# A change to a kernel

A Trainium2 kernel in Tile. Each change is traced through the code before it is run; then its result is given, and at the end why.

## The inputs

From the reference program:

~~~python
D_MODEL = 1024
BATCH = 1
SEQ = 512
DEPTH = 2
DEC_BATCH = 8
DEC_SEQ = 4
PAST_LEN = 4096
PAGE_SIZE = 128
N_MIXERS = 2
POOL_WINDOWS = (2, 4, 8, 16)
POOL_GROUPS = len(POOL_WINDOWS)
POOL_GROUP_DIM = D_MODEL // POOL_GROUPS
POOL_CTX = max(POOL_WINDOWS) - 1
N_HEADS = 8
HEAD_K = 128
HEAD_V = D_MODEL // N_HEADS
F_DIM = N_HEADS * HEAD_K
V_DIM = N_HEADS * HEAD_V
GLA_CHUNK = 64
D_FF = 2816
CONV_W = 3
N_POOL = (DEPTH + 1) // 2
N_HGRN = DEPTH // 2
EPS = 1e-6
kernel_name = "hybrid_pool_hgrn2_convffn_step"
_drawn_inputs = setup_inputs
def setup_inputs(seed: int = 0) -> dict:
    key = jax.random.key(seed)
    ks = jax.random.split(key, 24)
    f32 = jnp.float32
    nrm = lambda k, shape, s: jax.random.normal(k, shape, f32) * s
    return {
        "x_prompt": nrm(ks[0], (BATCH, SEQ, D_MODEL), 1.0),
        "x_sample": nrm(ks[1], (DEC_BATCH, DEC_SEQ, D_MODEL), 1.0),
        "state_pool": nrm(ks[2], (N_POOL, DEC_BATCH, POOL_CTX, D_MODEL), 1.0),
        "state_hgrn": nrm(ks[3], (N_HGRN, DEC_BATCH, N_HEADS, HEAD_K, HEAD_V), 0.5),
        "state_ffn_conv": nrm(ks[4], (DEPTH, DEC_BATCH, CONV_W - 1, 2 * D_FF), 1.0),
        "norm_mix_pre": 1.0 + nrm(ks[5], (DEPTH, D_MODEL), 0.05),
        "norm_mix_post": 1.0 + nrm(ks[6], (DEPTH, D_MODEL), 0.05),
        "norm_ffn_pre": 1.0 + nrm(ks[7], (DEPTH, D_MODEL), 0.05),
        "norm_ffn_post": 1.0 + nrm(ks[8], (DEPTH, D_MODEL), 0.05),
        "pool_w": nrm(ks[9], (N_POOL, POOL_GROUPS, POOL_GROUP_DIM, POOL_GROUP_DIM), POOL_GROUP_DIM ** -0.5),
        "pool_scale": 1.0 + nrm(ks[10], (N_POOL, D_MODEL), 0.1),
        "hgrn_w_in": nrm(ks[11], (N_HGRN, D_MODEL, 2 * F_DIM + 2 * V_DIM), D_MODEL ** -0.5),
        "hgrn_lb_logits": nrm(ks[12], (DEPTH, F_DIM), 0.5),
        "hgrn_gnorm": 1.0 + nrm(ks[13], (N_HGRN, HEAD_V), 0.05),
        "hgrn_w_out": nrm(ks[14], (N_HGRN, V_DIM, D_MODEL), V_DIM ** -0.5),
        "ffn_w_up": nrm(ks[15], (DEPTH, D_MODEL, 2 * D_FF), D_MODEL ** -0.5),
        "ffn_conv_w": nrm(ks[16], (DEPTH, CONV_W, 2 * D_FF), 0.5),
        "ffn_conv_b": nrm(ks[17], (DEPTH, 2 * D_FF), 0.02),
        "ffn_w_down": nrm(ks[18], (DEPTH, D_FF, D_MODEL), D_FF ** -0.5),
    }
def setup_inputs(seed=0):
    import zlib
    import numpy as np
    out = dict(_drawn_inputs(seed))
    spreads = {}
    factors = {}
    for name, (base, spread) in spreads.items():
        noise = np.random.default_rng([zlib.crc32(name.encode()), seed]).standard_normal(out[name].shape)
        drawn = base * np.exp(spread * noise) if base else spread * noise
        out[name] = __import__('jax').numpy.asarray(drawn.astype(out[name].dtype))
    for name, factor in factors.items():
        out[name] = (out[name] * factor).astype(out[name].dtype)
    return out
~~~

## The kernel

This version passes the check below. Parts that the changes do not touch are left out, as marked.

~~~python
from contextlib import ExitStack
import numpy as np
import concourse.bacc as _bacc
import concourse.bass as bass
import concourse.tile as _tile
from concourse import mybir as _mybir
from concourse._compat import with_exitstack
from concourse.bass_utils import run_bass_kernel_spmd
F32 = _mybir.dt.float32
F32R = _mybir.dt.float32r
I32 = _mybir.dt.int32
AF = _mybir.ActivationFunctionType
ALU = _mybir.AluOpType
P = 128
D = 1024
KT = 8
SEQ = 512
NB = 8
NL = 4
NS = NB * NL
TOK = SEQ + NS
HP = SEQ // 2
HS = NS // 2
HT = HP + HS
WIN = (2, 4, 8, 16)
CTX = 15
FF = 2816
NPAIR = FF // P
NH = 8
EPS = 1e-6
PARTS = (8, 7, 7)
LEVELS = (1, 2, 4, 8, 16, 32, 64)
BANDW = tuple(P + w - 1 for w in WIN)
BOFF = tuple(sum(BANDW[:i]) for i in range(4))
BTOT = sum(BANDW)
UW = 2 + SEQ + NB * 6
GRP_D = 4
GRP_U = 6
RS_SEED, RS_S = 1595561600.0, 0.99995631
RS_A, RS_C = -3.180956322605204, 2.9610539841936094
RS_B, RS_D = -0.6773422020261817, 0.9603053427686068
O_MPRE, O_MPOST, O_FPRE, O_FPOST = 0, 16, 32, 48
O_PSC, O_LB, O_GN = 64, 72, 88
O_CW, O_CB = 89, 89 + 264
NPAR = O_CB + 88
C_ID, C_ONE, C_SB, C_MASK, C_BM = 0, 128, 256, 256 + 192, 256 + 192 + 448
NCST = C_BM + NB
class Plan:
    def __init__(self, tc):
        self.tc, self.ops, self.acc, self.tiles, self.tags = tc, [], {}, {}, {}
    def engine(self, name, eng):
        plan = self
        class Engine:
            def __getattr__(self, op):
                return lambda *a, **k: plan.record(name, getattr(eng, op), op, a, k)
        return Engine()
    @staticmethod
    def area(ap):
        if not hasattr(ap, "tensor"):
            ap = ap[tuple(slice(None) for _ in ap.shape)]
        t, (ps, pn), free = ap.tensor, ap.ap[0], ap.ap[1:]
        lo = ap.offset % ps
        hi = lo + sum((n - 1) * st for st, n in free) + 1
        return t, ap.offset // ps, ap.offset // ps + pn, lo, hi
    def hold(self, ap):
        t, p0, p1, lo, hi = self.area(ap)
        w = max(h[0] for h in self.acc[t.name] if h[1] and h[5] < hi and lo < h[6])
        self.held = set(self.ops[w][5])
    held = set()
    def record(self, eng, fn, name, args, kw):
        i = len(self.ops)
        outs = [args[0]] + [kw[k] for k in ("accum_out",) if k in kw]
        ins = [a for a in list(args[1:]) + [v for k, v in kw.items() if k != "accum_out"] if hasattr(a, "shape")]
        preds, slots, firsts = self.held, [], set()
        self.held = set()
        for w, ap in [(False, a) for a in ins] + [(True, a) for a in outs]:
            if not hasattr(ap, "tensor") and not hasattr(ap, "tag"):
                continue
            if str(getattr(ap, "space", "")).endswith(bass.MemoryType.DRAM):
                continue
            t, p0, p1, lo, hi = self.area(ap)
            psum = str(ap.space).endswith(bass.MemoryType.PSUM)
            key = t.name
            if key not in self.tiles:
                self.tiles[key] = [t.tag, []]
                bufs = t.bufs or t.tag_meta.bufs
                self.tags.setdefault(t.tag, [bufs, []])[1].append(key)
                slots.append(key)
            tl = self.tiles[key][1]
            if tl and tl[0] != i:
                firsts.add(tl[0])
            if not tl or tl[-1] != i:
                tl.append(i)
            hist = self.acc.setdefault(key, [])
            keep = []
            for h in hist:
                j, hw, he, q0, q1, l0, h0 = h
                over = q0 < p1 and p0 < q1 and l0 < hi and lo < h0
                bank = psum and he != eng and l0 // 512 <= (hi - 1) // 512 and lo // 512 <= (h0 - 1) // 512
                if j != i and ((over and (w or hw)) or bank):
                    preds.add(j)
                if not (w and j != i and p0 <= q0 and q1 <= p1 and lo <= l0 and h0 <= hi and not psum):
                    keep.append(h)
            keep.append((i, w, eng, p0, p1, lo, hi))
            self.acc[key] = keep[-400:] if psum else keep
        firsts -= preds
        preds |= firsts
        self.ops.append([eng, fn, name, args, kw, preds, slots, self.cost(eng, name, args, kw), firsts])
    @staticmethod
    def cost(eng, name, args, kw):
        out = args[0]
        n = 1
        for v in out.shape[1:]:
            n *= v
        if eng == "PE":
            f32 = str(args[1].dtype).endswith("float32")
            m = 1
            for v in args[1].shape[1:]:
                m *= v
            if name == "transpose":
                return 0.113
            return max(4 * n, 4 * min(m, 128)) / 2400 + 0.008 if f32 else n / 2400 + 0.003
        if name == "dma_start":
            return 0.475 if eng == "SP" else 1.0
        if eng == "ACT":
            return 0.1 + n / 1200 + (0.05 if "scale" in kw else 0)
        if eng == "DVE":
            return 0.065 + n / (1550 if name == "tensor_scalar" else 960) + (0.06 if name.startswith("scalar_t") else 0)
        return 0.05 + n / 400
    def emit(self):
        ops, inf = self.ops, float("inf")
        n = len(ops)
        lat = {}
        names = ("PE", "DVE", "ACT", "POOL", "SP")
        for a in names:
            for b in names:
                lat[a, b] = 0.0 if a == b == "PE" else 0.13 if a == b else 0.18
        extra = [[] for _ in range(n)]
        for bufs, keys in self.tags.values():
            for q in range(bufs, len(keys)):
                extra[self.tiles[keys[q]][1][0]] += self.tiles[keys[q - bufs]][1]
        dma = lambda o: 2.0 + int(np.prod(o[3][0].shape)) * 4 / 359e3
        dur = [o[7] + (dma(o) if o[2] == "dma_start" else 0) for o in ops]
        tail = [0.0] * n
        nextpe = None
        for i in range(n - 1, -1, -1):
            o = ops[i]
            tail[i] += dur[i]
            if o[0] == "PE":
                if nextpe is not None:
                    tail[i] = max(tail[i], dur[i] + tail[nextpe])
                nextpe = i
            for j in set(o[5]) | {e for e in extra[i] if e < i}:
                tail[j] = max(tail[j], tail[i] + lat[ops[j][0], o[0]])
        succ = [[] for _ in range(n)]
        miss = [0] * n
        for i, o in enumerate(ops):
            miss[i] = len(o[5])
            for j in o[5]:
                succ[j].append(i)
        free = {e: 0.0 for e in names}
        dma_free = 0.0
        est = [0.0] * n
        ready = {e: [i for i in range(n) if ops[i][0] == e and not miss[i]] for e in names}
        end = [0.0] * n
        left = {k: len(v[1]) for k, v in self.tiles.items()}
        head = {t: list(v[1]) for t, v in self.tags.items()}
        open_at = {t: [0.0] * v[0] for t, v in self.tags.items()}
        order = []
        def slot_time(i):
            at = 0.0
            need = {}
            for k in ops[i][6]:
                t = self.tiles[k][0]
                c = need.get(t, 0)
                keys = head[t]
                free_n = len(open_at[t])
                if free_n <= c:
                    return inf
                if keys[c] != k and not k.startswith("pr"):
                    ahead = keys[0:keys.index(k)]
                    if t.startswith("t_"):
                        if free_n < 7 or len(ahead) > 60:
                            return inf
                    elif free_n < c + 2 or sum(not a.startswith("pr") for a in ahead) > c:
                        return inf
                at = max(at, sorted(open_at[t])[c])
                need[t] = c + 1
            return at
        for _ in range(n):
            best = None
            for e in names:
                if not ready[e]:
                    continue
                cand = []
                lo = inf
                for i in ready[e]:
                    s = slot_time(i) if ops[i][6] else 0.0
                    if s == inf:
                        continue
                    a = max(est[i], s, free[e])
                    cand.append((a, i))
                    lo = min(lo, a)
                if lo == inf:
                    continue
                if best is None or lo < best[0]:
                    best = (lo, e, cand)
            if best is None:
                for e in names:
                    for i in ready[e]:
                        print("BLK", e, i, ops[i][2], [(k, head[self.tiles[k][0]][:3], len(open_at[self.tiles[k][0]])) for k in ops[i][6]])
            assert best is not None, "no slot"
            lo, e, cand = best
            i = max((c for c in cand if c[0] <= lo + 0.01), key=lambda c: (tail[c[1]], -c[1]))[1]
            at = max(c[0] for c in cand if c[1] == i)
            ready[e].remove(i)
            o = ops[i]
            for k in o[6]:
                t = self.tiles[k][0]
                open_at[t].remove(min(open_at[t]))
                head[t].remove(k)
            free[e] = at + o[7]
            if o[2] == "dma_start":
                st = max(at + o[7] + 0.65, dma_free)
                dma_free = st + dma(o) - 2.0
                end[i] = dma_free + 1.0
            else:
                end[i] = free[e]
            order.append((at, i))
            for j in succ[i]:
                miss[j] -= 1
                est[j] = max(est[j], end[i] + lat[e, ops[j][0]])
                if not miss[j]:
                    ready[ops[j][0]].append(j)
            for k in {x for x in self.uses(i)}:
                left[k] -= 1
                if not left[k]:
                    last = max(end[x] for x in self.tiles[k][1])
                    open_at[self.tiles[k][0]].append(last + 0.1)
        self.order = order
        self.tail, self.end = tail, end
        last, made = {}, {}
        self.made = made
        dep = _mybir.DependencyInfo(_mybir.DependencyClass.NoSync, _mybir.DependencyReason.DATA)
        nc = self.tc.nc
        with self.tc.manual_schedule(engines={e.engine for e in (nc.tensor, nc.vector, nc.scalar, nc.gpsimd, nc.sync)}):
            for _, i in sorted(order):
                o = ops[i]
                r = made[i] = o[1](*o[3], **o[4])
    def uses(self, i):
        if not hasattr(self, "use"):
            self.use = {}
            for k, (_, l) in self.tiles.items():
                for x in l:
                    self.use.setdefault(x, []).append(k)
        return self.use.get(i, [])
@with_exitstack
def trunk_step(ctx: ExitStack, tc: _tile.TileContext, xT, xp, xs, spool, s0, fctx, par, gb0, cst, bands,
               pw, wup, wdn, win, wout, yT, o_pp, o_ps, o_hp, o_hs, o_ff):
    nc = tc.nc
    plan = Plan(tc)
    PE, DVE, ACT, POOL, SP = (plan.engine(*e) for e in (
        ("PE", nc.tensor), ("DVE", nc.vector), ("ACT", nc.scalar), ("POOL", nc.gpsimd), ("SP", nc.sync)))
    one = ctx.enter_context(tc.tile_pool(name="one", bufs=1))
    big = ctx.enter_context(tc.tile_pool(name="big", bufs=1))
    tp = ctx.enter_context(tc.tile_pool(name="tp", bufs=24))
    wp = ctx.enter_context(tc.tile_pool(name="wp", bufs=3))
    rp = ctx.enter_context(tc.tile_pool(name="rp", bufs=2))
    sm = ctx.enter_context(tc.tile_pool(name="sm", bufs=4))
    psp = ctx.enter_context(tc.tile_pool(name="psp", bufs=2, space=bass.MemoryType.PSUM))
    pap = ctx.enter_context(tc.tile_pool(name="pap", bufs=4, space=bass.MemoryType.PSUM))
    def tt(shape=(P, TOK), dt=F32):
        return tp.tile(list(shape), dt, tag="t", name="t")
    def kslot(dt, shape=(P, 2, HT)):
        return tp.tile(list(shape), dt, tag="k", name="k", bufs=KT)
    def ps2():
        return psp.tile([P, 2, 512], F32, tag="ps", name="ps")
    def ps1():
        return pap.tile([P, 512], F32, tag="pa", name="pa")
    stream = []
    for gidx in range(4):
        stream.append((pw[gidx], 4))
    up_i, dn_i = {}, {}
    def add_ffn(li):
        p0 = 0
        for pi, n in enumerate(PARTS):
            for j in range(p0, p0 + n):
                up_i[li, j] = len(stream)
                stream.append((wup[li, j], KT))
                up_i[li, NPAIR + j] = len(stream)
                stream.append((wup[li, NPAIR + j], KT))
            for o in range(KT):
                dn_i[li, pi, o] = len(stream)
                stream.append((wdn[pi][li, o], n))
            p0 += n
    hin_i, hout_i = {}, {}
# ... lines 297 to 300 left out
    for h in range(NH):
        hgrn_order.append(("g", h))
    for kind, h in hgrn_order:
        hin_i[kind, h] = len(stream)
        stream.append((win["qfig".index(kind) * NH + h], KT))
    for o in range(KT):
        hout_i[o] = len(stream)
        stream.append((wout[o], KT))
    add_ffn(1)
    prepared = {}
    special = {}
    nxt = [0]
    def ensure(upto):
        while nxt[0] <= min(upto, len(stream) - 1):
# ... lines 315 to 317 left out
            raw = wp.tile([P, KT * P], F32, tag="raw", name="raw")
            SP.dma_start(raw[:, 0:kc * P], src)
            chunks = []
            for c0 in range(0, kc, 4):
                n = min(4, kc - c0) * P
                if i in special:
                    sp, q = special[i]
                    wh, wl = sp[q + len(chunks)], sp[q + 2 + len(chunks)]
                else:
                    wh = wp.tile([P, 4 * P], F32R, tag="wh", name="wh", bufs=10)
                    wl = wp.tile([P, 4 * P], F32R, tag="wl", name="wl", bufs=10)
                r = raw[:, c0 * P:c0 * P + n]
                ACT.activation(wh[:, 0:n], r, AF.Identity)
                DVE.tensor_tensor(wl[:, 0:n], r, wh[:, 0:n].bitcast(F32), op=ALU.subtract)
                chunks.append((wh, wl))
            prepared[i] = chunks
    def spare_slot(blocks, tag=None):
        if tag is None:
            sp = [kslot(F32R, (P, 4 * P)) for _ in range(8)]
        else:
            t = big.tile([P, 8, 4 * P], F32R, tag=tag, name="sp")
            sp = [t[:, q, :] for q in range(8)]
        for q, i in enumerate(blocks):
            special[i] = (sp, 4 * q)
    LOOK = 3
    def wsl(i, k):
        wh, wl = prepared[i][k // 4]
        s = slice((k % 4) * P, (k % 4 + 1) * P)
        return wh[:, s], wl[:, s]
    def mm3(o, i, k, rH, rL, hf, first, last):
        wh, wl = wsl(i, k)
        PE.matmul(o, wh, rH(k, hf), start=first, stop=False)
        PE.matmul(o, wh, rL(k, hf), start=False, stop=False)
        PE.matmul(o, wl, rH(k, hf), start=False, stop=last)
    def block(i, rH, rL, kc, tick=None):
        t = ps2()
        for k in range(kc):
            for hf in range(2):
                mm3(t[:, hf, 0:HT], i, k, rH, rL, hf, k == 0, k == kc - 1)
                if tick:
                    tick()
        return t
    def group(idx, rH, rL, kc, each, hook=None, hold=(0, 0), pair=0, wide=()):
        for hf in range(2):
            held = []
            os_ = {}
            step = 0
            runs = [range(pair)] if pair and hf == 0 else []
            runs += [[g] for g in range(pair if runs else 0, len(idx))]
            for run in runs:
                for g in run:
                    if hf == 0 and g in wide:
                        if g == wide[0] or wide.index(g) % 2 == 0:
                            two = ps2()
                        os_[g] = two[:, wide.index(g) % 2, 0:HT]
                    else:
                        os_[g] = ps1()[:, 0:HT]
                for k in range(kc):
                    for g in run:
                        mm3(os_[g], idx[g], k, rH, rL, hf, k == 0, k == kc - 1)
                        for act in (hook or {}).get((hf, step), ()):
                            act()
                        step += 1
                for g in run:
                    held.append((g, os_[g]))
                if run[-1] >= hold[hf]:
                    for a in held:
                        each(a[0], a[1], hf)
                    held = []
    prm = one.tile([P, NPAR], F32, name="prm")
    cs = one.tile([P, NCST], F32, name="cs")
    wz = tt((P, 256))
    hx = [tt((P, 512)) for _ in range(2)]
    hy = [tt((P, 512)) for _ in range(2)]
    gb = [tt((P, 512)) for _ in range(2)]
    htok = [[kslot(F32, (P, 512)) for _ in range(2)] for _ in range(4)]
    bf = tt((P, BTOT))
    br = tt((P, BTOT))
    DVE.memset(wz, 0.0)
    for q in range(2):
        DVE.memset(hx[q][32:64, :], 0.0)
        DVE.memset(hx[q][64:P, :], 0.0)
    def load_tok(j):
        for q in range(2):
            SP.dma_start(htok[j][q], xp[j * P:(j + 1) * P, q * 512:(q + 1) * 512])
    load_tok(0)
    SP.dma_start(bf, bands[0])
    load_tok(1)
    for q in range(2):
        for s in range(2):
            POOL.dma_start(hx[q][64 + 32 * s:80 + 32 * s, :], xs[s * 16:(s + 1) * 16, q * 512:(q + 1) * 512])
        POOL.dma_start(gb[q][64:128, :], gb0[:, q * 512:(q + 1) * 512])
    SP.dma_start(prm[:, 0:O_CW], par[:, 0:O_CW])
    SP.dma_start(br, bands[1])
    SP.dma_start(cs[:, 0:C_MASK], cst[:, 0:C_MASK])
    for q in range(2):
        POOL.dma_start(hx[q][0:60, :], spool[0:60, q * 512:(q + 1) * 512])
        POOL.dma_start(hy[q][0:60, :], spool[60:120, q * 512:(q + 1) * 512])
    load_tok(2)
    load_tok(3)
    x = one.tile([P, KT, TOK], F32, name="x")
    ident = cs[:, C_ID:C_ID + P]
    ones = cs[:, C_ONE:C_ONE + P]
    def pcol(off):
        return prm[:, off:off + 1]
    def v2(t):
        return t.rearrange("p (a c) -> p a c", a=2)
    def rstd_into(out, raw, scale, w, z, a, b):
        DVE.tensor_scalar(w, raw, scale * RS_S, EPS * RS_S, op0=ALU.mult, op1=ALU.add)
        DVE.tensor_scalar(z.bitcast(I32), w.bitcast(I32), -0.5, RS_SEED, op0=ALU.mult, op1=ALU.add)
        DVE.tensor_tensor(a, z, z, op=ALU.mult)
        DVE.tensor_tensor(a, a, w, op=ALU.mult)
        DVE.scalar_tensor_tensor(b, a, RS_A, a, op0=ALU.add, op1=ALU.mult)
        DVE.scalar_tensor_tensor(w, a, RS_B, a, op0=ALU.add, op1=ALU.mult)
        DVE.scalar_tensor_tensor(b, b, RS_C, z, op0=ALU.add, op1=ALU.mult)
        DVE.scalar_tensor_tensor(out, w, RS_D, b, op0=ALU.add, op1=ALU.mult)
    def col_rstd(acc_half):
        pz = pap.tile([P, 512], F32, tag="pa", name="pr")
        plan.hold(acc_half)
        DVE.memset(pz[:, 2:3], 1.0)
        for c, n in enumerate((P, P, HS)):
            PE.matmul(pz[0:n, c:c + 1], acc_half[:, c * P:c * P + n], ones[:, 0:1], start=True, stop=True)
        r, w, z, a, b = (sm.tile([P, 3], F32, tag=f"c{q}", name="c") for q in range(5))
        rstd_into(r, pz[:, 0:3], 1.0 / D, w, z, a, b)
# ... lines 442 to 446 left out
    def spread(dg, out_half):
        pb = pap.tile([P, 512], F32, tag="pa", name="pr")
        PE.matmul(pb[:, 0:HT], ones, dg, start=True, stop=True)
        ACT.activation(out_half, pb[:, 0:HT], AF.Identity)
    def tok_rstd(srcs, n, p0):
        sl = slice(p0, p0 + n)
        ss, r, w, z, a, b, s2 = (sm.tile([P, 1], F32, tag=f"q{q}", name="q") if q < 5 + len(srcs) else None
                                 for q in range(7))
        junk = tt((P, 512))
        for q, src in enumerate(srcs):
            ACT.activation(junk[sl, :], src, AF.Square, accum_out=(ss, s2)[q][sl, :])
        if len(srcs) == 2:
            DVE.tensor_tensor(ss[sl, :], ss[sl, :], s2[sl, :], op=ALU.add)
        rstd_into(r[sl, :], ss[sl, :], 1.0 / D, w[sl, :], z[sl, :], a[sl, :], b[sl, :])
        return r
    def tok_tile(j):
        r = tok_rstd(htok[j], P, 0)
        DVE.tensor_scalar(htok[j][0], htok[j][0], r[:, 0:1], None, op0=ALU.mult)
        DVE.tensor_scalar(htok[j][1], htok[j][1], r[:, 0:1], None, op0=ALU.mult)
    def tok_sample():
        sl = slice(64, 112)
        r = tok_rstd([hx[q][sl, :] for q in range(2)], 48, 64)
        for q in range(2):
            DVE.scalar_tensor_tensor(hx[q][sl, :], hx[q][sl, :], r[sl, 0:1], gb[q][sl, :], op0=ALU.mult,
                                     op1=ALU.mult)
    def pool_state():
        for q in range(2):
            lt = tt((P, 512))
            POOL.tensor_tensor(lt[96:128, :], htok[3][q][96:128, :], gb[q][96:128, :], op=ALU.mult)
            POOL.dma_start(o_pp[:, q * 512:(q + 1) * 512], lt[113:128, :])
            for s in range(2):
                plan.hold(R0[:, 0, :])
                POOL.dma_start(o_ps[4 * s:4 * s + 4, CTX - NL:CTX, q * 512:(q + 1) * 512],
                               hx[q][64 + 32 * s:80 + 32 * s, :])
        plan.hold(R0[:, 0, :])
        POOL.dma_start(o_ps[:, 0:CTX - NL, :], spool.rearrange("(b c) d -> b c d", c=CTX)[:, NL:CTX, :])
    xh = big.tile([P, KT, 2, HT], F32R, tag="P0", name="xh")
    xl = big.tile([P, KT, 2, HT], F32R, tag="P1", name="xl")
    def getx(t):
        if isinstance(t, list):
            return lambda k, hf: t[k][:, hf, :]
        return lambda k, hf: t[:, k, hf, :]
    class Residual:
        def __init__(self, mget, acc, gpost, gnext, oh=None, ol=None, rnext=None):
            self.a = (mget, acc, gpost, gnext, oh, ol)
            self.rnext = rnext
            self.accn = None if gnext is None else tt()
        def start_a(self, hf):
            self.dg = col_rstd(v2(self.a[1])[:, hf, :])
        def start_b(self, hf):
            mget, acc, gpost, gnext, oh, ol = self.a
            rpost = tt((P, HT))
            spread(self.dg, rpost)
            an = None if gnext is None else v2(self.accn)[:, hf, :]
            sqs = {}
            def low(k):
                xk = v2(x[:, k, :])[:, hf, :]
                DVE.scalar_tensor_tensor(getx(ol)(k, hf), xk, pcol(gnext + k), oh[:, k, hf, :].bitcast(F32),
                                         op0=ALU.mult, op1=ALU.subtract)
                if k:
                    POOL.tensor_tensor(an, an, sqs.pop(k), op=ALU.add)
            def upd(k):
                t = tt((P, HT))
                DVE.scalar_tensor_tensor(t, mget(k, hf), pcol(gpost + k), rpost, op0=ALU.mult, op1=ALU.mult)
                return t
            t = upd(0)
            for k in range(KT):
                xk = v2(x[:, k, :])[:, hf, :]
                tn = upd(k + 1) if k + 1 < KT else None
                (POOL if gnext is None and k % 2 else DVE).tensor_tensor(xk, xk, t, op=ALU.add)
                t = tn
                if gnext is None:
                    SP.dma_start(v2(yT[:, k, :])[:, hf, :], xk)
                    continue
                ACT.activation(oh[:, k, hf, :], xk, AF.Identity, scale=pcol(gnext + k))
                if k == 0:
                    ACT.activation(an, xk, AF.Square)
                else:
                    sqs[k] = tt((P, HT))
                    ACT.activation(sqs[k], xk, AF.Square)
                    low(k - 1)
            if gnext is not None:
                low(KT - 1)
        def end_a(self, hf):
            self.de = col_rstd(v2(self.accn)[:, hf, :])
        def end_b(self, hf):
            spread(self.de, self.rnext[:, hf, :])
        def hooks(self):
            return {(0, 0): [lambda: self.start_a(1), lambda: self.end_a(0)], (0, 3): [lambda: self.end_b(0)],
                    (0, 7): [lambda: self.start_b(1)],
                    (0, 11): [lambda: self.end_a(1)], (0, 27): [lambda: self.end_b(1)]}
    R0 = rp.tile([P, 2, HT], F32, tag="R", name="R0")
    bs = ps1()
    for _ in range(10):
        PE.matmul(bs[:, 256:512], wz[:, 0:P], wz, start=True, stop=True)
    bankA = [ps2(), ps2()]
    def region(bank):
        return lambda f: bank[f // 4][:, (f // 2) % 2, (f % 2) * HP:(f % 2 + 1) * HP]
    def bmat(j, w, a, b):
        t = bf if j == 0 else br
        return t[:, BOFF[w] + a:BOFF[w] + b]
    def lhs(j, f):
        return htok[j][f // 4][:, (f % 4) * P:(f % 4 + 1) * P]
    def band(j, reg):
        for f in range(KT):
            w = f // 2
            r = reg(f)
            n = BANDW[w]
            if j % 2 == 0:
                PE.matmul(r[:, 0:n], lhs(j, f), bmat(j, w, 0, n), start=(f % 2 == 0 and j == 0),
                          stop=False, skip_group_check=True)
            else:
                PE.matmul(r[:, P:2 * P], lhs(j, f), bmat(j, w, 0, P), start=False, stop=(f % 2 == 1),
                          skip_group_check=True)
    def spill():
        for f in range(KT):
            w = f // 2
            n = BANDW[w]
            PE.matmul(regB(f)[:, 0:n - P], lhs(1, f), bmat(1, w, P, n), start=(f % 2 == 0),
                      stop=False, skip_group_check=True)
    def samples():
        for f in range(KT):
            o = bs[:, f * 32:(f + 1) * 32]
            fs = slice((f % 4) * P, (f % 4 + 1) * P)
            w = C_SB + (f // 2) * 48
            PE.matmul(o, hx[f // 4][0:112, fs], cs[0:112, w:w + 32], start=True, stop=False,
                      skip_group_check=True)
            PE.matmul(o[:, 16:32], hy[f // 4][0:60, fs], cs[0:60, w + 32:w + 48], start=False, stop=True,
                      skip_group_check=True)
        bsv = bs[:, 0:256].rearrange("p (f s t) -> p f s t", f=KT, s=2)
        ACT.activation(xh[:, :, :, HP:HT], bsv, AF.Identity)
        DVE.tensor_tensor(xl[:, :, :, HP:HT], bsv, xh[:, :, :, HP:HT].bitcast(F32), op=ALU.subtract)
    def evac_p(src, f, hf):
        dst_h, dst_l = xh[:, f, hf, 0:HP], xl[:, f, hf, 0:HP]
        ACT.activation(dst_h, src, AF.Identity, scale=pcol(O_MPRE + f))
        DVE.scalar_tensor_tensor(dst_l, src, pcol(O_MPRE + f), dst_h.bitcast(F32), op0=ALU.mult,
                                 op1=ALU.subtract)
    def project(hf, os=range(KT)):
        for o in os:
            gi, oc = o // 2, o % 2
            wh, wl = prepared[gi][0]
            d = ps1()[:, 0:HT]
            for kk in range(2):
                s = slice(kk * 256 + oc * P, kk * 256 + (oc + 1) * P)
                k = 2 * gi + kk
                PE.matmul(d, wh[:, s], xh[:, k, hf, :], start=(kk == 0), stop=False)
                PE.matmul(d, wh[:, s], xl[:, k, hf, :], start=False, stop=False)
                PE.matmul(d, wl[:, s], xh[:, k, hf, :], start=False, stop=(kk == 1))
            m = mp[:, o, hf, :]
            ACT.activation(m, d, AF.Identity, scale=pcol(O_PSC + o))
            if o == 0:
                ACT.activation(v2(accp)[:, hf, :], d, AF.Square, scale=pcol(O_PSC + o))
            else:
                sq = tt((P, HT))
                ACT.activation(sq, d, AF.Square, scale=pcol(O_PSC + o))
                (POOL if hf and o < KT - 2 else DVE).tensor_tensor(v2(accp)[:, hf, :], v2(accp)[:, hf, :], sq, op=ALU.add)
    mp = big.tile([P, KT, 2, HT], F32, tag="P2", name="mp")
    accp = tt()
# ... lines 605 to 615 left out
    for k in range(KT):
        SP.dma_start(x[:, k, :], xT[:, k, :])
    resp = Residual(getx(mp), accp, O_MPOST, O_FPRE, xh, xl, R0)
    resp.start_a(0)
# ... lines 620 to 627 left out
    for f in (0, 2, 4, 6, 1, 3, 5, 7):
        evac_p(regB(f), f, 1)
    plan.hold(v2(accp)[:, 0, :])
    SP.dma_start(prm[:, O_CW:], par[:, O_CW:])
    plan.hold(v2(accp)[:, 0, :])
    SP.dma_start(cs[:, C_MASK:], cst[:, C_MASK:])
    spare_slot([up_i[0, 2], up_i[0, NPAIR + 2]])
    def ffn(li, XH, XL, res, enter, mtile, leave, n_ahead):
        R = res.rnext
        cst_t = rp.tile([P, 2 * NPAIR * 18], F32, tag="fst", name="fst", bufs=1)
        if li == 0:
            plan.hold(v2(accp)[:, 0, :])
        SP.dma_start(cst_t[:, 0:2 * NPAIR * 16], fctx[li])
        cv = cst_t[:, 0:2 * NPAIR * 16].rearrange("p (j b c) -> p j b c", b=NB, c=2)
        pv = cst_t[:, 2 * NPAIR * 16:].rearrange("p (j c) -> p j c", c=2)
# ... lines 643 to 645 left out
        def cw(tap, j):
            return pcol(O_CW + (li * 3 + tap) * 44 + j)
        def new_u(j):
            u = tt((P, UW))
            us = u[:, 2 + SEQ:UW].rearrange("p (b c) -> p b c", c=6)
            POOL.memset(u[:, 0:2], 0.0)
            POOL.tensor_copy(us[:, :, 0:2], cv[:, j])
            return u, us
        def evac_half(u, us, o, hf):
            DVE.tensor_tensor(u[:, 2 + hf * HP:2 + (hf + 1) * HP], o[:, 0:HP], Rp[:, hf, :], op=ALU.mult)
            DVE.tensor_tensor(us[:, 4 * hf:4 * hf + 4, 2:6], o[:, HP:HT].rearrange("p (b t) -> p b t", t=NL),
                              Rs[:, hf], op=ALU.mult)
        def evac_full(u, us, ps):
            DVE.tensor_tensor(u[:, 2:2 + SEQ].rearrange("p (a c) -> p a c", a=2), ps[:, :, 0:HP], Rp, op=ALU.mult)
            DVE.tensor_tensor(us[:, :, 2:6].rearrange("p (a b) t -> p a b t", a=2),
                              ps[:, :, HP:HT].rearrange("p a (b t) -> p a b t", t=NL), Rs, op=ALU.mult)
        def conv(u, us, j):
            POOL.tensor_copy(cv[:, j], us[:, :, 4:6])
            POOL.tensor_copy(pv[:, j], u[:, SEQ:SEQ + 2])
            c = tt((P, UW))
            n = UW - 2
            ACT.activation(c[:, 2:UW], u[:, 2:UW], AF.Identity, bias=pcol(O_CB + li * 44 + j), scale=cw(2, j))
            DVE.scalar_tensor_tensor(c[:, 2:UW], u[:, 1:UW - 1], cw(1, j), c[:, 2:UW], op0=ALU.mult, op1=ALU.add)
            DVE.scalar_tensor_tensor(c[:, 2:UW], u[:, 0:n], cw(0, j), c[:, 2:UW], op0=ALU.mult, op1=ALU.add)
            return c
# ... lines 671 to 684 left out
            def sv(t):
                return t[:, 2 + SEQ:UW].rearrange("p (a b c) -> p a b c", a=2, c=6)[:, :, :, 2:6]
# ... lines 687 to 693 left out
        def do_down(pi, o, src, hf):
            if o == 0 and pi == 2 and acc[0] is None:
                acc[0] = tt()
            sl = slice(0, 2) if hf is None else slice(hf, hf + 1)
# ... lines 698 to 708 left out
            else:
                sq = tt()
                s = v2(sq)[:, sl, :]
                ACT.activation(s, m, AF.Square)
                (POOL if o < KT - GRP_D else DVE).tensor_tensor(a, a, s, op=ALU.add)
        p0 = 0
        for pi, n in enumerate(PARTS):
            j0 = p0
            blocks = []
# ... lines 718 to 723 left out
                def each(g, o, hf):
                    if hf == 0:
                        us_[g] = new_u(first[g])
                    evac_half(*us_[g], o, hf)
                    if hf == 1:
                        finish(*us_[g], first[g])
                        ensure(up_i[li, first[g]] + GRP_U)
                group([up_i[li, j] for j in first], rH, rL, KT, each, enter(res), (4, 2), 2,
                      (2, 3, 4, 5) if li == 0 else (0, 1, 2, 3))
            for j in blocks:
# ... lines 734 to 738 left out
                finish(u, us, j)
            yH = lambda k, hf: ys[j0 + k][0][:, hf, :]
            yL = lambda k, hf: ys[j0 + k][1][:, hf, :]
            i0, i1 = dn_i[li, pi, 0], dn_i[li, pi, 1]
            ensure(i1 + LOOK - 1)
# ... lines 744 to 756 left out
            if pi == 2:
                last = [dn_i[li, pi, o] for o in range(KT - GRP_D, KT)]
                ahead = last[-1] + n_ahead
                if n_ahead:
                    spare_slot([last[-1] + 1, last[-1] + 2])
                ensure(ahead)
                def each_d(g, o, hf):
                    do_down(2, KT - GRP_D + g, o, hf)
                    if hf == 1:
                        ensure(ahead + 1 + g)
                nres = []
                def hk():
                    nres.append(leave(acc[0]))
                    nres[0].start_a(0)
                group(last, yH, yL, n, each_d, {(1, 0): [hk], (1, 3): [lambda: nres[0].start_b(0)]})
                SP.dma_start(o_ff[li], cst_t)
            p0 += n
        return nres[0]
    m0 = big.tile([P, KT, 2, HT], F32, tag="P2", name="m0")
    lbm = one.tile([P, 8, KT], F32, name="lbm")
    def lower_bounds():
        l0, l1 = prm[:, O_LB:O_LB + 8], prm[:, O_LB + 8:O_LB + 16]
        DVE.tensor_tensor(lbm[:, 0, :], l0, l1, op=ALU.max)
        DVE.tensor_tensor(lbm[:, 1, :], l0, lbm[:, 0, :], op=ALU.subtract)
        DVE.tensor_tensor(lbm[:, 2, :], l1, lbm[:, 0, :], op=ALU.subtract)
        ACT.activation(lbm[:, 1:3, :], lbm[:, 1:3, :], AF.Exp)
        DVE.tensor_tensor(lbm[:, 3, :], lbm[:, 1, :], lbm[:, 2, :], op=ALU.add)
        DVE.reciprocal(lbm[:, 4, :], lbm[:, 3, :])
        DVE.tensor_tensor(lbm[:, 1, :], lbm[:, 1, :], lbm[:, 4, :], op=ALU.mult)
        DVE.tensor_tensor(lbm[:, 2, :], lbm[:, 2, :], lbm[:, 4, :], op=ALU.mult)
        DVE.tensor_tensor(lbm[:, 3, :], lbm[:, 1, :], lbm[:, 2, :], op=ALU.add)
        DVE.tensor_tensor(lbm[:, 5, :], lbm[:, 3, :], lbm[:, 1, :], op=ALU.subtract)
        DVE.tensor_scalar(lbm[:, 6, :], lbm[:, 5, :], -1.0, 1.0, op0=ALU.mult, op1=ALU.add)
    def leave0(acc):
        lower_bounds()
        return Residual(getx(m0), acc, O_FPOST, O_MPRE + 8, xh, xl, R1)
    R1 = rp.tile([P, 2, HT], F32, tag="R", name="R1")
    def enter0(res):
        return {(0, 0): [lambda: project(1), lambda: res.start_a(1), lambda: res.end_a(0)],
                (0, 3): [lambda: res.start_b(1)], (0, 7): [lambda: res.end_b(0)],
                (0, 27): [lambda: res.end_a(1)], (0, 39): [lambda: res.end_b(1)], (1, 0): [pool_state]}
    res0 = ffn(0, xh, xl, resp, enter0, m0, leave0, 2)
    idx = [hin_i[b] for b in hgrn_order[:GRP_U]]
    ensure(idx[-1])
    oh = big.tile([P, KT, 2, HT], F32R, tag="P2", name="oh")
    ol = [None] * NH
    hd = {}
    qm = one.tile([P, NB * 36], F32, name="qm")
    DVE.memset(qm, 0.0)
    def proj(ps, kind):
        u = tt()
        if kind == "g":
            DVE.tensor_tensor(v2(u), ps[:, :, 0:HT], R1, op=ALU.mult)
            return u
        DVE.tensor_tensor(u[:, 0:SEQ].rearrange("p (a c) -> p a c", a=2), ps[:, :, 0:HP], R1[:, :, 0:HP], op=ALU.mult)
        DVE.tensor_tensor(samp2(u), ps[:, :, HP:HT], R1[:, :, HP:HT], op=ALU.mult)
        return u
    def do_f(fx, h):
        F = tt()
        K = tt()
        ACT.activation(F, fx, AF.Sigmoid)
        ACT.activation(K, fx, AF.Sigmoid, scale=-1.0)
        DVE.tensor_scalar(F, F, lbm[:, 6, h:h + 1], lbm[:, 5, h:h + 1], op0=ALU.mult, op1=ALU.add)
        DVE.tensor_scalar(K, K, lbm[:, 6, h:h + 1], None, op0=ALU.mult)
        hd[h] = {"F": F, "K": K}
    def do_q(qx, h):
        q = tt()
        ACT.activation(q, qx, AF.Sigmoid)
        DVE.scalar_tensor_tensor(q, qx, float(P) ** -0.5, q, op0=ALU.mult, op1=ALU.mult)
        hd[h]["q"] = q
    def do_i(v, h):
        hd[h]["v"] = v
    def chunk(t, c):
        return t[:, c * P:(c + 1) * P]
    def samp(t):
        return t[:, SEQ:TOK]
    def samp2(t):
        return samp(t).rearrange("p (a c) -> p a c", a=2)
    def attention(h):
# ... lines 836 to 838 left out
        def load():
            st["s0"] = [tt((P, 4, P)) for _ in range(2)]
            for s in range(2):
                POOL.dma_start(st["s0"][s], s0[:, h, 4 * s:4 * s + 4, :])
        def stacked(out, t):
            t3 = sm.tile([P, 3, NS], F32, tag="t3", name="t3", bufs=2)
            ACT.activation(t3, samp(t).unsqueeze(1).broadcast_to([P, 3, NS]), AF.Identity)
            PE.transpose(out[0:96, 0:P], t3.rearrange("p a c -> p (a c)"), ident)
        def transposes():
# ... lines 848 to 851 left out
            V = tt((P, 4, P))
            ACT.activation(V, pt.rearrange("p (c e) -> p c e", c=4), AF.Identity)
            VV = tt((P, 2, P))
# ... lines 855 to 859 left out
        def diag():
            pd, pd2 = ps1(), ps1()
            for c in range(4):
                PE.matmul(pd[:, c * P:(c + 1) * P], chunk(K, c), chunk(q, c), start=True, stop=True)
            PE.matmul(pd2[0:NS, 0:NS], samp(K), samp(q), start=True, stop=True)
            A = tt((P, 4, P))
            DVE.tensor_tensor(A, pd.rearrange("p (c t) -> p c t", c=4),
                              ident.unsqueeze(1).broadcast_to([P, 4, P]), op=ALU.mult)
            As = sm.tile([P, NS], F32, tag="As", name="As", bufs=2)
# ... lines 869 to 873 left out
        def oddv(t, w):
            return t.rearrange("p (n r w) -> p n r w", r=2, w=w)
        def level(li):
# ... lines 877 to 880 left out
            if w >= 32:
                for j in range(0, P, 2 * w):
                    for c in range(4):
                        PE.matmul(pl[j:j + w, c * w:(c + 1) * w], chunk(K, c)[:, j:j + w],
                                  chunk(q, c)[:, j + w:j + 2 * w], start=True, stop=True)
                    ACT.activation(st["A"][j:j + w, :, j + w:j + 2 * w],
                                   pl[j:j + w, 0:4 * w].rearrange("p (c t) -> p c t", c=4), AF.Identity)
            else:
                for c in range(4):
                    PE.matmul(pl[:, c * 64:(c + 1) * 64].rearrange("p (n w) -> p n w", w=w), chunk(K, c),
                              oddv(chunk(q, c), w)[:, :, 1, :], start=True, stop=True)
                mk = cs[:, C_MASK + li * 64:C_MASK + (li + 1) * 64].bitcast(I32)
                if smp:
                    PE.matmul(pl[0:NS, 256:256 + HS].rearrange("p (n w) -> p n w", w=w), samp(K),
                              oddv(samp(q), w)[:, :, 1, :], start=True, stop=True)
                mk4 = mk.rearrange("p (n w) -> p n w", w=w).unsqueeze(1).broadcast_to([P, 4, nb, w])
                Av = st["A"].rearrange("p c (n r w) -> p c n r w", r=2, w=w)[:, :, :, 1, :]
# ... lines 898 to 941 left out
        def states():
            pu = ps1()
            for c in range(4):
                PE.matmul(pu[:, c * P:(c + 1) * P], st["Kt"][:, c, :], st["V"][:, c, :], start=True, stop=True)
            S = tt((P, 4, P))
            ACT.activation(S[:, 0, :], pu[:, 0:P], AF.Identity)
            for c in range(1, 4):
                DVE.scalar_tensor_tensor(S[:, c, :], S[:, c - 1, :], st["F"][:, c:c + 1], pu[:, c * P:(c + 1) * P],
                                         op0=ALU.mult, op1=ALU.add)
            POOL.dma_start(o_hp[:, h, :], S[:, 3, :])
            st["S"] = S
        def output():
# ... lines 954 to 967 left out
            ss, r, w, z, a, b = (sm.tile([P, 5], F32, tag=f"o{q}", name="o", bufs=2) for q in range(6))
# ... lines 969 to 990 left out
        def back():
            pq, pq2 = ps1(), ps1()
            for c in range(4):
                PE.transpose(pq[:, c * P:(c + 1) * P], st["on"][:, c, :], ident)
            PE.transpose(pq2[:, 0:NS], st["ons"][0:NS], ident[0:NS, 0:NS])
            o = kslot(F32)
            ACT.activation(o[:, :, 0:HP], pq.rearrange("p (a t) -> p a t", a=2), AF.Identity)
            ACT.activation(o[:, :, HP:HT], pq2[:, 0:NS].rearrange("p (a t) -> p a t", a=2), AF.Identity)
            hd[h]["on"] = o
        return [load, transposes, diag] + [lambda li=li: level(li) for li in range(len(LEVELS))] + \
            [ktrans, states, output, sstates, back]
    def do_g(gx, h):
        sg = tt()
        ACT.activation(sg, gx, AF.Sigmoid)
        DVE.scalar_tensor_tensor(sg, gx, pcol(O_GN), sg, op0=ALU.mult, op1=ALU.mult)
        DVE.tensor_tensor(v2(sg), hd[h]["on"], v2(sg), op=ALU.mult)
        ACT.activation(oh[:, h], v2(sg), AF.Identity)
        ol[h] = kslot(F32R)
        DVE.tensor_tensor(ol[h], v2(sg), oh[:, h].bitcast(F32), op=ALU.subtract)
    DO = {"f": do_f, "q": do_q, "i": do_i, "g": do_g}
# ... lines 1011 to 1013 left out
    def tick():
        pace[0] += pace[1]
        while pace[0] >= 1.0:
            pace[0] -= 1.0
            if pending:
                pending.pop(0)()
    ut = {}
    def each_p(g, o, hf):
        if hf == 0:
            ut[g] = tt()
        DVE.tensor_tensor(ut[g][:, hf * HP:(hf + 1) * HP], o[:, 0:HP], R1[:, hf, 0:HP], op=ALU.mult)
        DVE.tensor_tensor(samp2(ut[g])[:, hf, :], o[:, HP:HT], R1[:, hf, HP:HT], op=ALU.mult)
        if hf == 1:
            kind, h = hgrn_order[g]
            DO[kind](ut[g], h)
            if kind == "i":
                pending.extend(attention(h))
            ensure(idx[g] + GRP_U)
# ... lines 1032 to 1045 left out
    mo = big.tile([P, KT, 2, HT], F32, tag="P0", name="mo")
    acc1 = tt()
    tiles = {}
# ... lines 1049 to 1073 left out
    last = [hout_i[o] for o in range(KT - GRP_D, KT)]
    spare_slot([up_i[1, 0], up_i[1, NPAIR]], "P1")
    ensure(last[-1] + 2)
    def each_o(g, o, hf):
        do_out(KT - GRP_D + g, o, hf)
        if hf == 1:
            ensure(last[-1] + 3 + g)
    R2 = rp.tile([P, 2, HT], F32, tag="R", name="R2")
    res1 = Residual(getx(mo), acc1, O_MPOST + 8, O_FPRE + 8, oh, ol, R2)
    group(last, rH, rL, KT, each_o, {(1, 0): [lambda: res1.start_a(0)], (1, 3): [lambda: res1.start_b(0)]})
    m1 = big.tile([P, KT, 2, HT], F32, tag="P0", name="m1")
# ... lines 1085 to 1117 left out
def _cols(a):
    a = np.asarray(a)
    return np.ascontiguousarray(a.reshape(-1, P).T)
def kernel(**inputs):
    a = {k: np.asarray(v) for k, v in inputs.items()}
    xp, xs = a["x_prompt"][0], a["x_sample"].reshape(NS, D)
    order = np.concatenate([xp[:HP], xs[:HS], xp[HP:], xs[HS:]], axis=0)
# ... lines 1125 to 1130 left out
    def blocks(w, kc):
        k, m = w.shape[-2:]
        lead = w.shape[:-2]
        r = w.reshape(*lead, k // P, P, m // P, P)
        n = len(lead)
        r = r.transpose(*range(n), n + 2, n + 1, n, n + 3)
        return np.ascontiguousarray(r.reshape(*lead, m // P, P, kc * P))
# ... lines 1138 to 1156 left out
    ap = {k: nc.dram_tensor(k, v.shape, _mybir.dt.from_np(v.dtype), kind="ExternalInput").ap()
          for k, v in arrays.items()}
    op = {k: nc.dram_tensor(k, s, F32, kind="ExternalOutput").ap() for k, s in outs.items()}
# ... lines 1160 to 1179 left out
~~~

## The check

Each version is built for the chip and then run in the instruction-level simulator with its race detector on. The run must end, and the outputs must be finite and agree with the reference within bounds. A version can fail by a data race, a semaphore race, a deadlock, NaN or inf, wrong values, a read of memory that it has not written, or a refusal by the build. The simulator fills memory that was never written with NaN and refuses most reads of bytes that still belong to an earlier tile. Tile gives a tile its slot at its first write; tiles of one tag take their slots in the order in which the code first writes them, while other ready work may be reordered; a deadlock over slots is found when the kernel is built.

## Change 1, to the kernel above

~~~diff
--- before.py
+++ after.py
@@ -118,23 +118,27 @@
             for v in args[1].shape[1:]:
                 m *= v
             if name == "transpose":
-                return 0.113
-            return max(4 * n, 4 * min(m, 128)) / 2400 + 0.008 if f32 else n / 2400 + 0.003
+                return 0.11
+            return max(4 * n, 4 * min(m, 128)) / 2400 + 0.005 if f32 else n / 2400 + 0.003
         if name == "dma_start":
-            return 0.475 if eng == "SP" else 1.0
+            return 0.475 if eng == "SP" else 1.04
+        ins = [a for a in list(args[1:]) + list(kw.values()) if hasattr(a, "shape")]
+        cols = sum(all(v == 1 for v in a.shape[1:]) for a in ins) if n > 1 else 0
+        psum = any(str(getattr(a, "space", "")).endswith(bass.MemoryType.PSUM) for a in ins)
         if eng == "ACT":
-            return 0.1 + n / 1200 + (0.05 if "scale" in kw else 0)
+            return (0.0515 if psum else 0.0935) + n / 1200 + 0.0935 * cols
         if eng == "DVE":
-            return 0.065 + n / (1550 if name == "tensor_scalar" else 960) + (0.06 if name.startswith("scalar_t") else 0)
-        return 0.05 + n / 400
+            if name == "memset":
+                return 0.01 + n / 960
+            return 0.069 + n / (1920 if name == "tensor_scalar" and not psum else 960) + 0.06 * cols
+        return 0.13 + n / 475
     def emit(self):
         ops, inf = self.ops, float("inf")
         n = len(ops)
-        lat = {}
+        lat = {"ACT": (0.25, 0.14, 0.0, 0.17), "DVE": (0.22, 0.127, 0.128, 0.155), "PE": (0.0, 0.2, 0.2, 0.2),
+               "POOL": (0.31, 0.1, 0.15, 0.0), "SP": (0.0,) * 5}
         names = ("PE", "DVE", "ACT", "POOL", "SP")
-        for a in names:
-            for b in names:
-                lat[a, b] = 0.0 if a == b == "PE" else 0.13 if a == b else 0.18
+        lat = {(a, b): lat[a][q] if q < len(lat[a]) else 0.0 for a in names for q, b in enumerate(names)}
         extra = [[] for _ in range(n)]
         for bufs, keys in self.tags.values():
             for q in range(bufs, len(keys)):
@@ -223,7 +227,7 @@
             if o[2] == "dma_start":
                 st = max(at + o[7] + 0.65, dma_free)
                 dma_free = st + dma(o) - 2.0
-                end[i] = dma_free + 1.0
+                end[i] = dma_free + 0.91
             else:
                 end[i] = free[e]
             order.append((at, i))
@@ -239,14 +243,38 @@
                     open_at[self.tiles[k][0]].append(last + 0.1)
         self.order = order
         self.tail, self.end = tail, end
+        print("planned", max(end))
         last, made = {}, {}
         self.made = made
         dep = _mybir.DependencyInfo(_mybir.DependencyClass.NoSync, _mybir.DependencyReason.DATA)
         nc = self.tc.nc
         with self.tc.manual_schedule(engines={e.engine for e in (nc.tensor, nc.vector, nc.scalar, nc.gpsimd, nc.sync)}):
-            for _, i in sorted(order):
+            for _, i in sorted(order + self.fillers(order, end)):
+                if i < 0:
+                    self.filler()
+                    continue
                 o = ops[i]
                 r = made[i] = o[1](*o[3], **o[4])
+    def fillers(self, order, end):
+        if not self.filler:
+            return []
+        ops, key = self.ops, self.fill_bank.name
+        mine = [i for i in self.tiles[key][1]]
+        pe = sorted((t, i) for t, i in order if ops[i][0] == "PE")
+        stop = max(t for t, i in pe if i in mine)
+        others = {i: t for t, i in order if i in mine and ops[i][0] != "PE"}
+        lo = min((max(end[j] for j in ops[i][5]) for i in others), default=stop)
+        hi = max((end[i] for i in others), default=stop) + 0.3
+        out, last = [], min(t for t, i in pe if i in mine)
+        for t, i in pe:
+            at = last
+            while at + 0.13 < min(t, stop):
+                if at + 0.13 < lo or at > hi:
+                    out.append((at, -1))
+                at += 0.115
+            last = max(last, end[i])
+        return out
+    filler = None
     def uses(self, i):
         if not hasattr(self, "use"):
             self.use = {}
@@ -386,7 +414,7 @@
                     held = []
     prm = one.tile([P, NPAR], F32, name="prm")
     cs = one.tile([P, NCST], F32, name="cs")
-    wz = tt((P, 256))
+    wz = one.tile([P, 64], F32, name="wz")
     hx = [tt((P, 512)) for _ in range(2)]
     hy = [tt((P, 512)) for _ in range(2)]
     gb = [tt((P, 512)) for _ in range(2)]
@@ -537,8 +565,10 @@
                     (0, 11): [lambda: self.end_a(1)], (0, 27): [lambda: self.end_b(1)]}
     R0 = rp.tile([P, 2, HT], F32, tag="R", name="R0")
     bs = ps1()
-    for _ in range(10):
-        PE.matmul(bs[:, 256:512], wz[:, 0:P], wz, start=True, stop=True)
+    def warm(eng):
+        eng.matmul(bs[0:64, 256:320], wz, wz, start=True, stop=True)
+    warm(PE)
+    plan.filler, plan.fill_bank = lambda: warm(nc.tensor), plan.area(bs)[0]
     bankA = [ps2(), ps2()]
     def region(bank):
         return lambda f: bank[f // 4][:, (f // 2) % 2, (f % 2) * HP:(f % 2 + 1) * HP]
@@ -793,6 +823,7 @@
     R1 = rp.tile([P, 2, HT], F32, tag="R", name="R1")
     def enter0(res):
         return {(0, 0): [lambda: project(1), lambda: res.start_a(1), lambda: res.end_a(0)],
+                (0, 5): [lambda: warm(PE)],
                 (0, 3): [lambda: res.start_b(1)], (0, 7): [lambda: res.end_b(0)],
                 (0, 27): [lambda: res.end_a(1)], (0, 39): [lambda: res.end_b(1)], (1, 0): [pool_state]}
     res0 = ffn(0, xh, xl, resp, enter0, m0, leave0, 2)
~~~

### Trace

1. Hunks in order.
 - `cost`: new constants per engine, with counts of [P,1] inputs and PSUM inputs.
 - `emit`: the `lat` table is rebuilt, DMA end becomes +0.91, a print is added.
 - `emit` loop: `order + self.fillers(order, end)`; an entry with index -1 calls `self.filler()`.
 - `fillers`: places extra matmuls in planned PE gaps; default `filler = None`.
 - `wz`: from a `t` slot of [P,256] to pool `one`, [P,64], 256 bytes a partition.
 - Ten warm matmuls on `bs[:, 256:512]` become one `warm(PE)` on `bs[0:64, 256:320]` plus fillers through `nc.tensor`.
 - `enter0`: `(0, 5): [lambda: warm(PE)]`, a last use of `bs`.

2. Does the new cost code run? `ins` keeps only values with `shape`, so enums drop out; `accum_out` counts as a column, affecting time only. The `lat` comprehension reads the old dictionary and binds the new one afterwards. "PE" has four entries and the fifth index gives 0.0; "SP" has five. All 25 keys exist. These numbers decide order, not dependencies: `preds` comes from `record`, untouched.

3. Is the warm matmul legal? `wz` is [128,64] as stationary and moving operand: K=128, M=64, N=64, output [64,64]. `bs[0:64, 256:320]` matches, lies in one 2 KiB bank and starts at partition 0. Both operands are fp32.

4. Who writes `wz`? `DVE.memset(wz, 0.0)` still stands before, covering the whole tile. The recorded first warm has it as predecessor, and fillers come after that warm. No unwritten bytes are read. A slot of tag `t` is released; the growth in `one` is 256 bytes.

5. Do fillers stay inside the life of `bs`? `last` starts at the first warm's time and becomes its end after that entry, so the first filler sorts after it. The bound `at + 0.13 < min(t, stop)` puts the last before the final warm, whose time is `stop`. Both ends of the life are recorded ops, so the slot is taken before and kept past every filler. `at` grows by 0.115, so each loop ends. The key from `plan.area(bs)[0].name` is the key `record` uses.

6. Can a filler meet the ACT or DVE read of `bs` in `samples()`? The filler writes columns 256:320, the readers take 0:256, same bank, so a collision would matter. The plan leaves out the window `lo`..`hi`, but planned time is not real time. What closes it is that the filler is traced on tile `bs` inside `manual_schedule`, and Tile serializes same-bank accesses of two engines within a tensor. The final warm also has both evacuations among its `preds` through the `bank` test.

7. Does `start=True` on a filler damage an open sum? The Trainium skill's PSUM page states that the first-matmul flag clears written bits for the whole bank on the quadrants written, data untouched. Here that is bank `bs`, quadrants 0 and 1. `samples()` has for each f a start matmul on 32 columns, then `start=False` on columns 16:32. A filler between the two would turn the second into an overwrite. A filler needs a planned gap over 0.13 between them. The second needs `hy`, `cs` and the first, with PE to PE latency 0.0. When `hy` has landed, its start equals the first's end, and PE `tail` is monotone in index, so it is taken next: no gap. Between f=0's second and f=1's first a filler is harmless, as f=1 starts afresh.

8. Can `hy` be late? For f=4..7 the state rows of `hx[1]` are requested just before `hy[1]`, about 1.04 later. If `hx[1]` were the last input, f=4 would start and a gap could follow. But `hx[1]` also needs `tok_sample`: two squares, an addition, the eight-op `rstd_into`, and a scaling on DVE. That work competes with the prompt tiles. The call position of `samples()` is in a part left out, so the planned gap cannot be computed. With a late `hy`, f=5's own start would clear f=4's bits in the earlier version too, so its schedule depends on `hy` being there; the timing change on POOL DMA is 4%. The suspicion stays as a residual risk, not a finding.

9. Are the bits needed after the samples? The evacuations read data only and no later matmul accumulates into `bs`. The final warm clears bits on a finished bank. Whether the group check objects to it, given that `samples` used `skip_group_check=True`, no printed line shows.

10. Does holding `bs` longer exhaust tag `pa` (4 slots)? With li=0, the pair g=0,1 takes two `ps1` tiles; `wide` 2..5 uses `ps2`. With `bs` that is three, leaving one. `project(1)` takes its eight tiles one by one, each ending in ACT reads; every `pr` tile finishes without a further slot of `pa`. A non-`pr` tile may not pass another non-`pr` tile, so the second pair tile follows the eight. The final warm needs no slot and only the `bs` evacuations and earlier warms, so it goes in the first idle PE moment after them. No cycle arises.

11. Does new ordering break other groups? In `band`, f=3 relies on f=2's start in its bank without an edge. Both read `htok[j][0]` and the same `bf`, so they become ready together and the lower index wins by `tail`, whatever the costs. Bodies of `ffn`, `col_rstd` and `diag` are partly left out but are not edited.

12. Weighing: the riskiest new access is the filler with `start=True` in the bank of the sample sums. It is closed by the zero PE gap between the two matmuls of each f, and against the readers by Tile's same-bank ordering. What remains is a late `hy`, giving wrong values, or a changed plan running out of slots. Neither follows from the printed lines, so the forecast is a pass.

Verdict before the run: it passes the check (chance of passing: 71 in 100).

### Result

The version passed the check.

## Why change 1 passed

A near version read memory that it had not written, or went out of bounds:

~~~text
RuntimeError: Attempt to read data for sbuf tensor wz_81 (id: 8) accessed memory that's uninitialized
~~~

From that version to this one:

~~~diff
--- before.py
+++ after.py
@@ -266,5 +266,5 @@
         lo = min((max(end[j] for j in ops[i][5]) for i in others), default=stop)
         hi = max((end[i] for i in others), default=stop) + 0.3
-        out, last = [], 0.0
+        out, last = [], min(t for t, i in pe if i in mine)
         for t, i in pe:
             at = last
~~~

The easiest place to break is the start of the fillers. They are issued by `warm(nc.tensor)`, outside `Plan.record`, so no recorded predecessor puts them after `DVE.memset(wz, 0.0)`; only their place in `sorted(order + self.fillers(order, end))` does.

`last` starts at `min(t for t, i in pe if i in mine)`, the planned time of the first warm on `bs`. That warm is recorded and has the memset as predecessor, planned at least 0.22 after the memset's end. PE entries up to its time satisfy no filler test, and after it `last` becomes its `end`. Every filler is therefore traced after the memset, and Tile's dependency tracking orders the read after the write.

The near version began at `last = 0.0`. The memset costs 0.01 + 64/960, about 0.077, so the first warm stands no earlier than about 0.297. The PE operations using loaded data come later still, so 0.0 + 0.13 passes the gap test. The entry `(0.0, -1)` sorts ahead of every real operation, even a memset at 0.0. A matmul on unwritten `wz` came first, as the message for `wz_81` says. The rule comes from the code and the message.

The trace in hindsight. The forecast was right. Steps 4 and 5 decided it: the memset precedes the recorded first warm, and `last` keeps fillers after that warm. Step 12 ranked another access as riskiest, the filler inside the sample sums; the near run shows that the read of `wz` was the fragile one, which step 5 had already closed. 

The pass settles, for this build and schedule in the simulator, the doubts left by steps 8, 9 and 12: the sums came out right, no check refused the last warm, and slots sufficed. Steps 8 and 9 rested on left-out or unseen lines. A run on the chip: not run.

To carry over. Where a change inserts instructions outside the recorded dependencies and places them only by planned time, check that the earliest possible one sorts after the write of each operand it reads.
